# A change to a kernel

A Trainium2 kernel in raw Bass. Each change is traced through the code before it is run; then its result is given, and at the end why.

## The inputs

From the reference program:

~~~python
D_MODEL = 1024
BATCH = 1
SEQ = 512
DEPTH = 1
CHUNK = 64
Q_BLOCK = 128
CONV_DIM = D_MODEL // 2
CONV_WIDTH = 3
N_HEADS = 8
NOPE_DIM = 64
ROPE_DIM = 32
V_DIM = 64
Q_LORA = 384
KV_LORA = 256
ROPE_THETA = 10000.0
D_FF = 2816
PLE_DIM = 256
EPS = 1e-6
QK_DIM = NOPE_DIM + ROPE_DIM
SPLIT_SIZES = (CONV_DIM, CONV_DIM, CONV_DIM, Q_LORA, KV_LORA, ROPE_DIM, D_MODEL, D_MODEL)
N_IN = CONV_DIM * 3 + Q_LORA + KV_LORA + ROPE_DIM + 2 * D_MODEL
DEPTH_2 = 2
N_MIXERS = 3
EXPAND = 2
D_INNER = EXPAND * D_MODEL
GLA_HEADS = 4
GLA_DK = D_MODEL // GLA_HEADS
GLA_DV = D_INNER // GLA_HEADS
GLA_RANK = 16
GLA_GATE_NORM = 16.0
GLA_CHUNK = 64
DSA_HEADS = 16
DSA_HEAD_DIM = D_INNER // DSA_HEADS
IDX_HEADS = 8
IDX_DIM = 64
TOPK_MAX = 256
ATTN_SCALE = DSA_HEAD_DIM ** -0.5
INDEX_SCALE = (IDX_HEADS ** -0.5) * (IDX_DIM ** -0.5)
CONV_WIDTH_2 = 31
ROPE_THETA_2 = 500000.0
DSA_ROT_DIM = DSA_HEAD_DIM // 4
IDX_ROT_DIM = IDX_DIM // 4
ALPHA = (2 * DEPTH_2) ** 0.25
NORM_EPS = 1e-5
def setup_inputs(seed=0):
    out = dict(first_inputs(seed))
    for name, value in second_inputs(seed + 1).items():
        if name != "x":
            out[name + "_2"] = value
    return out
def setup_inputs(seed=0):
    import zlib
    import numpy as np
    out = dict(_drawn_inputs(seed))
    spreads = {}
    factors = {'g_q_lat': 8.0,
     'g_kv_lat': 7.359,
     'b_ffn_conv': 7.149,
     'gla_b_a_2': 7.194,
     'gla_gn_g_2': 8.0}
    for name, (base, spread) in spreads.items():
        noise = np.random.default_rng([zlib.crc32(name.encode()), seed]).standard_normal(out[name].shape)
        drawn = base * np.exp(spread * noise) if base else spread * noise
        out[name] = __import__('jax').numpy.asarray(drawn.astype(out[name].dtype))
    for name, factor in factors.items():
        out[name] = (out[name] * factor).astype(out[name].dtype)
    return out
~~~

## The kernel

This version passes the check below. Parts that the changes do not touch are left out, as marked.

~~~python
import numpy as np
from contextlib import ExitStack
import concourse.bass as bass
from concourse import mybir
F32 = mybir.dt.float32
F32R = mybir.dt.float32r
I32 = mybir.dt.int32
U32 = mybir.dt.uint32
ACT = mybir.ActivationFunctionType
ALU = mybir.AluOpType
P = 128
T = 512
# ... lines 13 to 20 left out
JF = DFF // P
HJ = JF // 2
# ... lines 23 to 39 left out
EARLY_HALF, LATE_HALF = slice(0, T // 2), slice(T // 2, T)
SEVEN = 7
STAGES = [("lat", 6), ("attn", NH - 2 + 3 * JC + 2), ("mix", 3 * KD), ("wo", KD), ("res1", 1),
          ("up0", 2 * HJ), ("down0", 12), ("up1", 2 * HJ), ("down1", 12),
# ... lines 44 to 158 left out
def build(nc, ins, out):
    ctx = ExitStack()
    with ctx:
# ... lines 162 to 214 left out
        f_hi, f_lo = pair(0, HJ)
# ... lines 216 to 238 left out
        def seven_tokens(t, k):
            x = ((op_hi[:, k], op_lo[:, k]) if t == 0 else (op_hi[:, 4 + k], op_lo[:, 4 + k]) if t in (3, 5) else
                 (apart_hi[:, k], apart_lo[:, k]) if t in (1, 4) else (mixed_hi[:, k], mixed_lo[:, k]))
            some = LATE_HALF if t in (4, 5, 6) else EARLY_HALF
# ... lines 243 to 249 left out
        def kept_late(m):
            return fx[:, 8, LATE_HALF if m % 2 else EARLY_HALF]
# ... lines 252 to 261 left out
        down_third_hi = half_tiles(r2, 22, 2)
        down_mixed_hi, down_mixed_lo = whole_tiles(r2, 28, 4), whole_tiles(area, 4, 4)
        def down_third_lo(k):
            return (spare_mask, spare_reset)[k // 2][:, LATE_HALF if k % 2 else EARLY_HALF]
# ... lines 266 to 281 left out
        def down_tokens(t, k):
            if t == 4:
                return down_third_hi[:, k], down_third_lo(k)
            x = (f_hi[:, k], f_lo[:, k]) if t in (0, 1) else (f_hi[:, 4 + k], f_lo[:, 4 + k]) if t in (3, 5) else (down_mixed_hi[:, k], down_mixed_lo[:, k])
            some = LATE_HALF if t in (1, 5, 6) else EARLY_HALF
# ... lines 287 to 289 left out
        def down_kept_late(g):
            return fx[:, 4, LATE_HALF if g % 2 else EARLY_HALF]
# ... lines 292 to 295 left out
        def down_apart_tokens(k):
            return ps[2 * (k % 2)]
        def down_mixed_tokens(k):
            return ps[2 * (k % 2) + 1]
        PAIRS = KD // 2
# ... lines 301 to 404 left out
        S = {}
# ... lines 406 to 428 left out
        stage("tmix", 1,
              ["e0", "l0", "y0", "e1", "l1", "y1", "apart0", "mixed0", "e2", "y2", "l2", "apart1", "mixed1", "e3", "y3", "l3", "apart2", "mixed2", "apart3", "mixed3"],
              sum([[f"t{n}{x[1]}" for n in (3, 1, 2, 4)] if x[0] == "t" else [f"lapart{x[1]}", f"lmixed{x[1]}"] for x in TOKEN_ORDER], []),
# ... lines 432 to 450 left out
        for half in (0, 1):
            stage(f"up{half}", HJ, ["g0", "ge", "v0", "hi"],
# ... lines 453 to 457 left out
            late = 5 - half
            stage(f"tdown{half}", 1, [x for i in range(HJ) for x in (
                      ([f"{n}{i - late - 1}" for n in ("first", "third", "mixed")] if 0 <= i - late - 1 < 4 else [])
                      + ([f"x{i}"] if i < 4 else [f"y{i - 4}"] if i < 8 else []) + ([f"l{i - late}"] if 0 <= i - late < 4 else []))],
                  [x for i in range(HJ) for x in (
                      ([f"l{n}{i - late - 1}" for n in ("first", "third", "mixed")] if 0 <= i - late - 1 < 4 else [])
                      + ([f"t{n}{i - late}" for n in (3, 1, 2, 4)] if 0 <= i - late < 4 else []))], [])
# ... lines 465 to 549 left out
        def ple_stage(name, t):
            first = ["g0", "g1", "hi0", "g2", "hi1", "t0", "g3", "hi2", "t1", "hi3", "t2", "t3"]
            late = [x for m in range(4, KD) for x in (f"g{m}", f"hi{m}", f"t{m}")]
            if t:
                stage(name, 1, first + late,
# ... lines 555 to 628 left out
        def _(sp):
# ... lines 630 to 696 left out
            early, late = C0["mla_bias"], C0["inv_freq"]
            sp.dma_start(cst[:, 0:early], ins["consts"][:, 0:early]).then_inc(cst_in, 16)
            sp.dma_start(cst[:, late:], ins["consts"][:, late:]).then_inc(cst_in, 16)
# ... lines 700 to 703 left out
            sp.dma_start(cst[:, early:late], ins["consts"][:, early:late]).then_inc(cst_rest, 16)
# ... lines 705 to 967 left out
        def _(pe):
# ... lines 969 to 1232 left out
            def gate_pair(m):
                both, early, late = both_bank[:, EARLY_HALF], apart_bank[:, EARLY_HALF], apart_bank[:, LATE_HALF]
                seven(m, 0, both, start=True)
                seven(m, 1, late, start=True)
# ... lines 1237 to 1242 left out
                seven(m, 5, late, stop=True)
# ... lines 1244 to 1267 left out
            early, late = [(k, k) for k in range(KD - 1)], [(KD - 1, KD - 1)]
# ... lines 1269 to 1274 left out
            blocks(ps[0][:, :], u % 2, late, mix_hi, mix_lo, start=False).then_inc(unit_done, 1)
            blocks(ps[1][:, :], (u + 1) % 2, early[2:] + late, mix_hi, mix_lo, start=False).then_inc(unit_done, 1)
# ... lines 1277 to 1337 left out
            for half in (0, 1):
# ... lines 1339 to 1341 left out
                if half:
# ... lines 1343 to 1348 left out
                    with pe.Fori(0, (HJ - 1) // 2) as i:
# ... lines 1350 to 1354 left out
                else:
# ... lines 1356 to 1360 left out
                    for blk in range(4, HJ):
# ... lines 1362 to 1368 left out
                pe.wait_ge(up_d.sem, up_d.at("lo", HJ - 2))
# ... lines 1370 to 1385 left out
                def down_rest(g, out, first, start):
                    for k in range(3):
                        if g == PAIRS * half and first == 0 and k == 2:
                            pe.wait_ge(up_d.sem, up_d.at("lo", HJ - 1))
# ... lines 1390 to 1395 left out
                for j in DOWN:
                    g = PAIRS * half + j
                    both, early, late = down_both[:, EARLY_HALF], down_apart[:, EARLY_HALF], down_apart[:, LATE_HALF]
# ... lines 1399 to 1403 left out
                    down_seven(g, 1, late, start=True)
# ... lines 1405 to 1410 left out
                    down_seven(g, 5, late)
# ... lines 1412 to 1676 left out
            def ln_blockwise(u0, name):
                a, d = S[name]["act"], S[name]["dve"]
                n = len(ln_tiles(name))
                late = [(n - 2) % 3, (n - 1) % 3]
                columns = [3 - sum(late), 3, *late]
                for c in range(4):
                    s = (u0 + c) % 2
                    pe.wait_ge(split_ready, u0 + c + 1)
                    for kk in range(2):
                        k = 2 * c + kk
                        pe.wait_ge(a.sem, a.at(f"hi{k}"))
                        for m in columns:
                            if k == 0 and m in late:
                                pe.wait_ge(a.sem, a.at(f"e{6 + late.index(m)}"))
# ... lines 1691 to 1928 left out
        def _(act):
# ... lines 1930 to 2110 left out
            ta, td, tz = enter(act, "act", "tmix", (), "attn")
            load_p(ins["p"])
            def tokens_in(j):
                if j >= 2:
                    act.wait_ge(td.sem, td.at(f"t4{j - 2}"))
                ta.done(act.activation(upper_early(j), h[:, j, EARLY_HALF], ACT.Copy, scale=gcol("g_mix_pre", j)), f"e{j}")
            def tokens_late(j):
                if j != 1:
                    act.wait_ge(*((d.sem, d.at("gb0")), None, (td.sem, td.at("lmixed0")), (d.sem, d.at("gb1")))[j])
                ta.done(act.activation(apart_tokens(j)[:, EARLY_HALF], h[:, j, LATE_HALF], ACT.Copy, scale=gcol("g_mix_pre", j)), f"l{j}")
            def tokens_lower(j):
                ta.done(act.activation(lower_tokens(j), h[:, 4 + j], ACT.Copy, scale=gcol("g_mix_pre", 4 + j)), f"y{j}")
            def tokens_high(j):
                for x, ready, o, src in (("apart", "t2", apart_hi[:, j], apart_tokens(j)), ("mixed", "t4", mixed_hi[:, j], mixed_tokens(j))):
                    act.wait_ge(td.sem, td.at(f"{ready}{j}"))
                    hi(ta, f"{x}{j}", o, src[:, :])
# ... lines 2127 to 2133 left out
            def seven_high(m, t):
# ... lines 2135 to 2141 left out
                elif first:
                    act.wait_ge(td.sem, td.total)
# ... lines 2144 to 2170 left out
            for m in GATED:
# ... lines 2172 to 2184 left out
                seven_kept("k2", m, 2, kept_both[:, LATE_HALF], both)
                mixed_high(m - 2)
                seven_kept("k5", m, 3, kept_late(m), apart_bank[:, LATE_HALF])
# ... lines 2188 to 2237 left out
            for half in (0, 1):
                name = f"up{half}"
                a, d, z = enter(act, "act", name, after="down0" if half else "res1")
                ta, td, tz = enter(act, "act", f"tdown{half}", (), "down0" if half else "res1")
                down_a, late, base = S[f"down{half}"]["act"], 5 - half, PAIRS * half
                def down_tokens_high(k):
                    for x, ready, o, src in (("first", "t2", f_hi[:, k, LATE_HALF], down_apart_tokens(k)[:, EARLY_HALF]),
                                             ("third", "t2", down_third_hi[:, k], down_apart_tokens(k)[:, LATE_HALF]),
                                             ("mixed", "t4", down_mixed_hi[:, k], down_mixed_tokens(k)[:, :])):
                        act.wait_ge(td.sem, td.at(f"{ready}{k}"))
                        hi(ta, f"{x}{k}", o, src)
                def down_seven_high(g, t):
                    if t in (0, 1):
                        act.wait_ge(*(down_product(g - 1, 4 + t) if g > base else (unit_done, down_unit(base) - 1)))
# ... lines 2252 to 2255 left out
                    elif g > base:
                        act.wait_ge(*down_product(g - 1, 6 if t == 2 else 3))
                    else:
                        act.wait_ge(td.sem, td.total)
# ... lines 2260 to 2266 left out
                def ffn_conv(i, n, banks):
                    x, blk = "gv"[n], i + (half * HJ + n * JF)
                    act.wait_ge(d.sem, d.at(x, i))
                    if n and i:
                        act.wait_ge(d.sem, d.at("pr", i - 1))
                    a.done(act.activation(fx[:, 5 + n, :], ps[banks + n][:, :], ACT.Identity, bias=gcol("b_ffn_conv", blk),
                                          scale=gcol("conv_ffn_w", blk + 4 * JF)), f"{x}0")
                    if n == 0:
                        act.wait_ge(d.sem, d.at("g2", i))
                        a.done(act.activation(ps[banks][:, :], fx[:, 5, :], ACT.Gelu_apprx_tanh), "ge")
                def down_kept_in(name, g, t, o, x):
                    act.wait_ge(*down_product(g, t))
                    down_a.done(act.activation(o, x, ACT.Copy), f"{name}{g - base}")
                def ffn_high(i, banks):
                    act.wait_ge(d.sem, d.at("pr", i))
                    if i < 8:
                        o, name = (down_upper(i), f"x{i}") if i < 4 else (down_lower(i - 4), f"y{i - 4}")
                        if i >= 6:
                            act.wait_ge(td.sem, td.at(f"t4{i - 6}"))
                        ta.done(act.activation(o, ps[banks + 1][:, :], ACT.Copy), name)
                    hi(a, "hi", f_hi[:, i], ps[banks + 1][:, :])
                for i in range(HJ):
                    banks = up_bank(half, i)
                    if 0 <= i - late - 1 < 4:
                        down_tokens_high(i - late - 1)
                    if i == HJ - 1:
                        for t in range(4):
                            down_seven_high(base, t)
                    ffn_conv(i, 0, banks)
                    if i == HJ - 1:
                        enter(act, "act", f"down{half}", (), f"tdown{half}")
                        down_kept_in("k1", base, 0, down_kept[:, EARLY_HALF], down_both[:, EARLY_HALF])
                    ffn_conv(i, 1, banks)
                    if i < HJ - 1:
                        ffn_high(i, banks)
                    if 0 <= i - late < 4:
                        k = i - late
                        if k >= 2:
                            act.wait_ge(td.sem, td.at(f"lmixed{k - 2}"))
                        ta.done(act.activation(down_apart_tokens(k)[:, EARLY_HALF], down_upper(k)[:, LATE_HALF], ACT.Copy), f"l{k}")
# ... lines 2307 to 2314 left out
                down_seven_high(base, 4)
                for j in DOWN:
                    g = base + j
# ... lines 2318 to 2321 left out
                    down_kept_in("k2", g, 2, down_kept[:, LATE_HALF], down_both[:, EARLY_HALF])
# ... lines 2323 to 2326 left out
                    down_kept_in("k5", g, 3, down_kept_late(g), down_apart[:, LATE_HALF])
                    if j == 0:
                        act.wait_ge(up_d.sem, up_d.at("pr", HJ - 1))
                        hi(up_a, "hi", f_hi[:, HJ - 1], ps[5][:, :])
# ... lines 2331 to 2750 left out
        def _(dve):
            def lo(steps, name, o, src, high):
                steps.done(dve.tensor_tensor(o, src, high.bitcast(F32), ALU.subtract), name)
# ... lines 2754 to 2759 left out
            def sync(steps, name, i=0):
                dve.wait_ge(steps.sem, steps.at(name, i))
# ... lines 2762 to 3076 left out
            ta, td, tz = enter(dve, "dve", "tmix", (), "attn")
            def gate_scaled(m, ready_a, ready_b):
                banks = (apart_bank, both_bank) if m != 1 else (ps[4], ps[5])
                for g, x, bank, ready in zip("ab", gate_tiles(m), banks, (ready_a, ready_b)):
# ... lines 3081 to 3094 left out
            def tokens_mixed(j):
                early, lower, apart, mixed = upper_early(j), lower_tokens(j), apart_tokens(j), mixed_tokens(j)
                sync(ta, f"y{j}")
                sync(ta, f"l{j}")
                td.done(dve.tensor_tensor(apart[:, LATE_HALF], lower[:, LATE_HALF], apart[:, EARLY_HALF], ALU.subtract), f"t3{j}")
                td.done(dve.tensor_tensor(apart[:, EARLY_HALF], apart[:, EARLY_HALF], early, ALU.subtract), f"t1{j}")
                sync(td, f"t1{j}")
                td.done(dve.tensor_tensor(mixed[:, EARLY_HALF], apart[:, LATE_HALF], early, ALU.add), f"t2{j}")
                sync(td, f"t2{j}")
                td.done(dve.tensor_tensor(mixed[:, LATE_HALF], lower[:, EARLY_HALF], mixed[:, EARLY_HALF], ALU.subtract), f"t4{j}")
            def tokens_low(j):
                for x, o_lo, src, o_hi in (("apart", apart_lo[:, j], apart_tokens(j), apart_hi[:, j]), ("mixed", mixed_lo[:, j], mixed_tokens(j), mixed_hi[:, j])):
                    sync(ta, f"{x}{j}")
                    lo(td, f"l{x}{j}", o_lo, src[:, :], o_hi)
            def seven_sum(m, n):
                before = parts_before(m, 4)
                if n == 0 and m == GATED[0]:
                    sync(td, "lmixed3")
# ... lines 3113 to 3134 left out
            for m in GATED:
                seven_sum(m, 0)
                seven_sum(m, 1)
                if m > GATED[0]:
                    gate_scaled(m - 1, (d.sem, d.at(f"g{m - 1}")), product_done(m - 1, 6))
                seven_low(m, 1)
                seven_sum(m, 2)
                seven_low(m, 2)
                seven_sum(m, 3)
                seven_low(m, 4)
                mix_both(m - 2)
                seven_low(m, 5)
                dve.wait_ge(*product_done(m, 4))
                sync(a, f"k5{m}")
                add(d, f"u{m}", both_bank[:, LATE_HALF], both_bank[:, EARLY_HALF], kept_late(m))
                mix_low(m - 2)
                dve.wait_ge(*product_done(m, 5))
                sync(a, f"k2{m}")
                add(d, f"g{m}", apart_bank[:, :], apart_bank[:, :], kept_both)
            mix_both(KD - 2)
            mix_low(KD - 2)
            gate_scaled(KD - 1, (d.sem, d.at(f"g{KD - 1}")), product_done(KD - 1, 6))
            mix_both(KD - 1)
            mix_low(KD - 1)
            def split_p(a, d, o_hi=p_hi, o_lo=p_lo, raws=p_raw):
                for n in range(2):
                    sync(a, f"ph{n}")
                    lo(d, f"pl{n}", o_lo[:, n], raws[n], o_hi[:, n])
            a, d, z = enter(dve, "dve", "wo")
            d.done(dve.tensor_copy(ones_r, ones), "ones")
            split_p(a, d, p_early_hi, p_early_lo)
            for m in range(1, KD):
                sync(a, f"sq{m}")
                if m > 1:
                    sync(d, f"v{m - 1}")
                add(d, f"v{m}", ps[7][:, :] if m < KD - 1 else acc, sqs(m), sqs(0) if m == 1 else ps[7][:, :])
            a, d, z = enter(dve, "dve", "res1", ())
            def res1_sum(m):
                if m >= 2:
                    sync(a, f"sq{m - 2}")
                stt(d, f"sc{m}", res_tile(m), fbuf[:, m], gcol("g_mix_post", m), ps[6][:, :], ALU.mult, ALU.mult)
                sync(d, f"sc{m}")
                add(d, f"h{m}", res_tile(m), res_tile(m), h[:, m])
            def res1_low(m):
                sync(a, f"hi{m}")
                stt(d, f"lo{m}", op_lo[:, m], res_tile(m), gcol("g_ffn_pre", m), op_hi[:, m].bitcast(F32), ALU.mult, ALU.subtract)
            def res1_squares(m):
                sync(a, f"sq{m}")
                if m > 1:
                    sync(d, f"w{m - 1}")
                add(d, f"w{m}", ps[5][:, :] if m < KD - 1 else acc, sqs(m), sqs(0) if m == 1 else ps[5][:, :])
            sync(a, "sqrt")
            d.done(dve.reciprocal(ln_column(4), ln_column(4)), "rs")
            sync(z, "root")
            for m in range(0, KD, 2):
                res1_sum(m)
                res1_sum(m + 1)
                res1_low(m)
                res1_low(m + 1)
                if m > 2:
                    res1_squares(m - 2)
                if m:
                    res1_squares(m - 1)
            res1_squares(KD - 2)
            res1_squares(KD - 1)
            sync(a, "sqrt2")
            d.done(dve.reciprocal(row_column(6), ln_column(3)), "rs2")
            sync(d, "rs2")
            row_high(d, "2", row_column(6))
            row_low(d, "2", row_column(6))
            row_rows(d, z, "2", "res1", 6)
            for half in (0, 1):
                name = f"up{half}"
                a, d, z = enter(dve, "dve", name, after="down0" if half else "res1")
                ta, td, tz = enter(dve, "dve", f"tdown{half}", (), "down0" if half else "res1")
                late, base = 5 - half, PAIRS * half
                def down_tokens_mixed(k):
                    upper, lower, apart, mixed = down_upper(k), down_lower(k), down_apart_tokens(k), down_mixed_tokens(k)
                    sync(ta, f"l{k}")
                    td.done(dve.tensor_tensor(apart[:, LATE_HALF], lower[:, LATE_HALF], apart[:, EARLY_HALF], ALU.subtract), f"t3{k}")
                    td.done(dve.tensor_tensor(apart[:, EARLY_HALF], apart[:, EARLY_HALF], upper[:, EARLY_HALF], ALU.subtract), f"t1{k}")
                    sync(td, f"t1{k}")
# ... lines 3217 to 3228 stand in the diff
                        dve.wait_ge(*gate_landed(down_unit(g) + 1))
                        dve.wait_ge(lower_in, 16 * (g + 1))
                        if g == base:
                            dve.wait_ge(td.sem, td.total)
                    elif n == 1:
                        dve.wait_ge(down_sum, 4 * g + 1)
                    if g or n >= 2:
                        dve.wait_ge(down_low, 4 * g + n - 2 + 1 if n >= 2 else 4 * g)
                    o, x, y = ((ps[2], down_quarter(g, 1, 0), down_quarter(g, 1, 1)), (ps[3], ps[2][:, :], down_quarter(g, 0, 0)),
                               (ps[2], down_quarter(g, 0, 0), down_quarter(g, 1, 0)), (ps[3], down_quarter(g, 0, 1), ps[3][:, :]))[n]
                    dve.tensor_tensor(o[:, :], x, y, ALU.subtract if n else ALU.add).then_inc(down_sum, 1)
                def down_seven_low(g, t):
                    hi, lo = down_flat(g, t)
                    dve.wait_ge(down_hi, SEVEN * g + t + 1)
                    dve.tensor_tensor(lo, down_source(g, t), hi.bitcast(F32), ALU.subtract).then_inc(down_low, 1)
                def ffn_scaled(i, n, banks):
                    dve.wait_ge(unit_done, U0[name] + (4 if half == 0 and i < 2 else 2 * i + n + 1))
                    mul(d, "gv"[n], ps[banks + n][:, :], ps[banks + n][:, :], rs)
                def ffn_conv(i, n, banks):
                    x, c, y = "gv"[n], ps[banks + n], fx[:, 5 + n, :]
                    blk = i + (half * HJ + n * JF)
                    sync(a, f"{x}0", i)
                    stt(d, f"{x}1", y[:, 1:T], c[:, 0:T - 1], gcol("conv_ffn_w", blk + 2 * JF), y[:, 1:T], ALU.mult, ALU.add)
                    sync(d, f"{x}1", i)
                    stt(d, f"{x}2", y[:, 2:T], c[:, 0:T - 2], gcol("conv_ffn_w", blk), y[:, 2:T], ALU.mult, ALU.add)
                def ffn_product(i, banks):
                    sync(d, "v2", i)
                    sync(a, "ge", i)
                    mul(d, "pr", ps[banks + 1][:, :], ps[banks][:, :], fx[:, 6, :])
                def ffn_low(i, banks):
                    sync(a, "hi", i)
                    lo(d, "lo", f_lo[:, i], ps[banks + 1][:, :], f_hi[:, i])
                for i in range(HJ):
                    banks = up_bank(half, i)
                    if i == HJ - 1:
                        down_seven_sum(base, 0)
                        down_seven_sum(base, 1)
# ... lines 3266 to 3284 stand in the diff
                    ra, rd, rz = enter(dve, "dve", "rope", (), "up0")
                    pos, magic = ps[4][:, :], 1.5 * 2 ** 23
                def rope_angles():
                    rd.done(dve.tensor_copy(pos, rope_cos[:, 1].bitcast(I32)), "pos")
                    sync(rd, "pos")
                    for n in range(2):
                        rd.done(dve.tensor_scalar(later_angle(n), pos, const("inv_freq")[:, 1 + n:2 + n], None, ALU.mult), f"ang{n}")
                    for n in range(2):
                        sync(rd, f"ang{n}")
                        rd.done(dve.tensor_scalar(later_turns(n), later_angle(n), 1.0 / (2 * np.pi), magic, ALU.mult, ALU.add), f"turn{n}")
                def rope_reduced(step):
                    for n in range(2):
                        sync(rd, f"red{step}{n}" if step else f"whole{n}")
                        stt(rd, f"red{step + 1}{n}", later_angle(n), later_turns(n), -TURN[step], later_angle(n), ALU.mult, ALU.add)
                def rope_whole():
                    for n in range(2):
                        sync(rd, f"turn{n}")
                        rd.done(dve.tensor_scalar(later_turns(n), later_turns(n), magic, None, ALU.subtract), f"whole{n}")
                    rope_reduced(0)
                def rope_clipped():
                    rope_reduced(2)
                    for n in range(2):
                        sync(rd, f"red3{n}")
                        rd.done(dve.tensor_scalar(later_angle(n), later_angle(n), PI, -PI, ALU.min, ALU.max), f"clip{n}")
                def rope_signed():
                    for n in range(2):
                        sync(ra, f"abs{n}")
                        rd.done(dve.tensor_scalar(later_turns(n), later_turns(n), -1.0, np.pi / 2, ALU.mult, ALU.add), f"quarter{n}")
                    for n in range(2):
                        sync(ra, f"sin{n}")
                        rd.done(dve.tensor_scalar(rope_sin[:, 1 + n, :], rope_sin[:, 1 + n, :], const("sign")[:, 1 + n:2 + n], None, ALU.mult), f"sin{n}")
                    split_p(ra, rd)
                name = f"down{half}"
                a, d, z = enter(dve, "dve", name, after=f"up{half}")
                def down_squares(m):
                    sync(a, f"sq{m}")
                    if m > 1:
                        sync(d, f"v{m - 1}")
                    add(d, f"v{m}", ps[6][:, :] if m < KD - 1 else acc, sqs(m), sqs(0) if m == 1 else ps[6][:, :])
                def down_tail_sum(g):
                    m = 2 * (g - base) + 1
                    dve.wait_ge(unit_done, down_unit(g) + 3)
                    sync(d, f"e{m}")
                    add(d, f"f{m}", fbuf[:, m], fbuf[:, m], down_tail[:, :])
                for j in DOWN:
                    g = base + j
                    if j:
                        down_seven_sum(g, 3)
                        down_seven_low(g, 4)
                        down_tail_sum(g - 1)
                        down_seven_low(g, 5)
                        if half:
                            if j > 1:
                                down_squares(2 * j - 2)
                            down_squares(2 * j - 1)
                    dve.wait_ge(*down_product(g, 4))
                    sync(a, f"k5{j}")
                    add(d, f"u{j}", down_both[:, LATE_HALF], down_both[:, EARLY_HALF], down_kept_late(g))
                    if j < DOWN[-1]:
                        down_seven_sum(g + 1, 0)
                        down_seven_sum(g + 1, 1)
                    if half == 0 and j == 0:
                        rope_angles()
                    elif half == 0 and j == 1:
                        rope_whole()
                    elif half == 0 and j == 2:
                        rope_reduced(1)
                    elif half == 0:
                        rope_clipped()
                    dve.wait_ge(down_first, g + 1)
                    sync(a, f"k2{j}")
                    if half:
                        add(d, f"g{j}", down_apart[:, :], down_apart[:, :], down_kept)
                        sync(d, f"g{j}")
                        add(d, f"f{2 * j}", fbuf[:, 2 * j], fbuf[:, 2 * j], down_apart[:, :])
                        dve.wait_ge(*down_product(g, 6))
                        add(d, f"e{2 * j + 1}", fbuf[:, 2 * j + 1], fbuf[:, 2 * j + 1], down_both[:, :])
                    else:
                        add(d, f"f{2 * j}", fbuf[:, 2 * j], down_apart[:, :], down_kept)
                        dve.wait_ge(*down_product(g, 6))
                        d.done(dve.tensor_copy(fbuf[:, 2 * j + 1], down_both[:, :]), f"e{2 * j + 1}")
                    if j < DOWN[-1]:
                        down_seven_low(g + 1, 1)
                        down_seven_sum(g + 1, 2)
                        down_seven_low(g + 1, 2)
                down_tail_sum(base + DOWN[-1])
# ... lines 3371 to 3884 left out
def weight_units(a):
# ... lines 3886 to 3938 left out
    for half in range(2):
        first = half * HJ
# ... lines 3941 to 3943 left out
        for j in range(first, (half + 1) * HJ):
            put(col(w, j * P))
            put(col(w, DFF + j * P))
        down = a["w_ffn_down"][0][half * HJ * P:(half + 1) * HJ * P]
# ... lines 3948 to 4046 left out
~~~

## The check

Each version is built for the chip and then run in the instruction-level simulator with its race detector on. The run must end, and the outputs must be finite and agree with the reference within bounds. A version can fail by a data race, a semaphore race, a deadlock, NaN or inf, wrong values, a read of memory that it has not written, or a refusal by the build. The simulator fills memory that was never written with NaN and refuses most reads of bytes that still belong to an earlier tile.

## Change 1, to the kernel above

~~~diff
--- before.py
+++ after.py
@@ -3217,12 +3217,14 @@
                     td.done(dve.tensor_tensor(mixed[:, EARLY_HALF], apart[:, LATE_HALF], upper[:, EARLY_HALF], ALU.add), f"t2{k}")
                     sync(td, f"t2{k}")
                     td.done(dve.tensor_tensor(mixed[:, LATE_HALF], lower[:, EARLY_HALF], mixed[:, EARLY_HALF], ALU.subtract), f"t4{k}")
-                def down_tokens_low(k):
+                def down_apart_low(k):
+                    sync(ta, f"third{k}")
                     for x, o_lo, src, o_hi in (("first", f_lo[:, k, LATE_HALF], down_apart_tokens(k)[:, EARLY_HALF], f_hi[:, k, LATE_HALF]),
-                                               ("third", down_third_lo(k), down_apart_tokens(k)[:, LATE_HALF], down_third_hi[:, k]),
-                                               ("mixed", down_mixed_lo[:, k], down_mixed_tokens(k)[:, :], down_mixed_hi[:, k])):
-                        sync(ta, f"{x}{k}")
+                                               ("third", down_third_lo(k), down_apart_tokens(k)[:, LATE_HALF], down_third_hi[:, k])):
                         lo(td, f"l{x}{k}", o_lo, src, o_hi)
+                def down_mixed_low(k):
+                    sync(ta, f"mixed{k}")
+                    lo(td, f"lmixed{k}", down_mixed_lo[:, k], down_mixed_tokens(k)[:, :], down_mixed_hi[:, k])
                 def down_seven_sum(g, n):
                     if n == 0:
                         dve.wait_ge(*gate_landed(down_unit(g)))
@@ -3266,19 +3268,22 @@
                         down_seven_low(base, 1)
                         down_seven_sum(base, 2)
                         down_seven_low(base, 2)
-                    for n in range(2):
-                        ffn_scaled(i, n, banks)
-                        if n and i == HJ - 1:
-                            down_seven_sum(base, 3)
-                        ffn_conv(i, n, banks)
+                    ffn_scaled(i, 0, banks)
+                    if 0 <= i - late - 1 < 4:
+                        down_apart_low(i - late - 1)
+                    ffn_conv(i, 0, banks)
+                    ffn_scaled(i, 1, banks)
+                    if 0 <= i - late - 1 < 4:
+                        down_mixed_low(i - late - 1)
+                    elif i == HJ - 1:
+                        down_seven_sum(base, 3)
+                    ffn_conv(i, 1, banks)
                     if i == HJ - 1:
                         down_seven_low(base, 4)
                     ffn_product(i, banks)
                     if i == HJ - 1:
                         down_seven_low(base, 5)
                     ffn_low(i, banks)
-                    if 0 <= i - late - 1 < 4:
-                        down_tokens_low(i - late - 1)
                     if 0 <= i - late < 4:
                         down_tokens_mixed(i - late)
                 if half == 0:
~~~

### Trace

1. The diff, in order.
 - Hunk 1 splits `down_tokens_low(k)` in two. `down_apart_low(k)` does one `sync(ta, f"third{k}")`, then the subtractions `lfirst` (into `f_lo[:, k, LATE_HALF]`) and `lthird` (into `down_third_lo(k)`), both reading bank `ps[2 * (k % 2)]`. `down_mixed_low(k)` syncs on `mixed{k}` and does `lmixed` from `ps[2 * (k % 2) + 1]` into `down_mixed_lo[:, k]`. The sync on `first{k}` goes.
 - Hunk 2a unrolls the `for n in range(2)` loop, with `down_apart_low` between `ffn_scaled(i, 0, banks)` and `ffn_conv(i, 0, banks)`.
 - Hunk 2b puts `down_mixed_low` after `ffn_scaled(i, 1, banks)`, and makes `down_seven_sum(base, 3)` an `elif`.
 - Hunk 2c drops the old call after `ffn_low`.

2. The constants: DFF is 2816, so `JF = DFF // P` is 22 and `HJ` is 11. `late = 5 - half` is 5 for half 0 and 4 for half 1. The condition `0 <= i - late - 1 < 4` therefore holds for i = 6..9 in half 0 and i = 5..8 in half 1. The last trip is i = 10.

3. Does the `elif i == HJ - 1` ever lose `down_seven_sum(base, 3)`? At i = 10, `i - late - 1` is 4 in half 0 and 5 in half 1, both outside the range. The branch is reached, and the sum stands after `ffn_scaled(10, 1)` and before `ffn_conv(10, 1)`, the same place as in the old loop, where `if n and i == HJ - 1` stood between the two calls. The `down_sum` sequence is unchanged.

4. Does the declared step order still match? The tdown stage's DVE list gives, per i, `lfirst`, `lthird`, `lmixed` of k = i-late-1, then `t3 t1 t2 t4` of i-late. For half 0, i = 7: the list gives lfirst1, lthird1, lmixed1, then t32, t12, t22, t42. The new code issues lfirst1 and lthird1 after `g`, lmixed1 after `v`, and `down_tokens_mixed(2)` at the end. The `td` order is identical. Between them come `d` steps, which belong to the up stage. The `d` order (g, g1, g2, v, v1, v2, pr, lo) is also unchanged.

5. Is the removed sync on `first{k}` covered? ACT's `down_tokens_high` issues first, third, mixed through `hi(ta, ...)`, in that order, and the tdown stage's ACT list puts them in the same order. ACT's queue is strict FIFO, as the Trainium skill's PSUM page states, and the increments come with completion. The threshold for `third{k}` is one above that for `first{k}` on the same counter, so it cannot be met until both are in. The `f_hi[:, k, LATE_HALF]` that `lfirst` reads is thus written.

6. Can DVE now wait for something that ACT does only after DVE moves on? Trip i = 6, half 0: DVE issues `g` of trip 6, then waits for third0. ACT's trip 6 begins with `down_tokens_high(0)`, before `ffn_conv(6, 0, banks)`. It needs `t20` and `t40`, which DVE issued at the end of trip 5 in `down_tokens_mixed(0)`. The work ACT must finish first belongs to trip 5: `pr` of 5 for `ffn_high`, and `l0`. DVE has issued pr and lo of trip 5 by then. So third0 and mixed0 arrive without needing anything of DVE's trip 6. ACT then waits for `g` of 6, already issued. No cycle.

7. The middle and last trips. At i = 8, half 0, k = 2 for the lows. ACT's end-of-trip `l3` waits for `lmixed1`, issued in DVE's trip 7. At i = 9, k = 3, and `i - late` is 4, so no token remains. Half 1 at i = 5, k = 0: ACT needs `t40`, from DVE's trip 4, where i-late is 0. At i = 8, k = 3 closes the set. `td.total` is met before `down_seven_sum(base, 0)` at i = 10, so `if g == base: dve.wait_ge(td.sem, td.total)` does not stall for ever.

8. Do the moved reads meet another engine in the same bank? The skill's PSUM page says two engines on one bank and quadrant at once collide, reads included. For k = 1 the apart reads are in `ps[2]`, and DVE starts only after third1 is complete, when ACT's next access is mixed1 in `ps[3]`. The old code could begin `lfirst` while ACT was reading the third part of that same bank, so the new wait is stricter. `lmixed1` reads `ps[3]` after `mixed1`, ACT's last read there. The l-token that ACT writes in the same trip goes to `ps[2 * (k % 2)]` with k one higher, the other even bank, which is `ps[0]` here.

9. Could ACT's `l{k+2}` overwrite the apart bank before `lthird{k}` has read it? ACT waits for `lmixed{k}`, and DVE issues lmixed after lfirst and lthird on its strict FIFO queue, on the same counter. That closes the reuse. DVE's own `t3{k+2}` follows the same order through `sync(ta, f"l{k}")`.

10. The up banks come from `up_bank`, whose body is left out. The matmuls of the coming unit may run under the moved reads, yet the lows of a trip and the matmuls of the trip after it already overlapped in time, since in the up loop DVE waits for PE only in `ffn_scaled`. The visible last trip uses `ps[5]` as `banks + 1`, matching banks 4 and 5. The tokens occupy 0 to 3 through trip 9 either way.

11. Do the earlier writes land on bytes still in use? `f_lo[:, k]` was written whole by `ffn_low(k)` six trips earlier (five in half 1) on the same engine. In half 1 the `down_third_lo` and `down_mixed_lo` tiles were read by PE in down0. DVE has by then passed `ffn_scaled(5, 0)`, a wait for up1's unit 11, and in down0 its `down_tail_sum` waited for `down_unit(g) + 3`. The skill's tensor page says matmuls complete in program order, so those reads are over. In half 0 the wait at i = 6 is unit 13; the earlier life of the spare tiles is left out, and no printed line uses them between units 13 and 14.

12. Does `ffn_conv` lose an order through the insertion? `ffn_conv(i, 0)` still begins with `sync(a, f"{x}0", i)`. The inserted subtractions touch neither `ps[banks]` nor `fx[:, 5 + n]`. Operands keep their shapes, half a row for the apart parts and a full row for mixed, so legality is as in the old lines.

13. Weighing: the merged wait is implied by a monotone counter, the step order is kept, and no wait cycle appears. The riskiest new access is `lfirst{k}` reading `ps[2 * (k % 2)]` in mid-trip; `sync(ta, f"third{k}")` closes it on the read side and `td.at(f"lmixed{k - 2}")` on the reuse side. What stays open is the left-out bank and tile maps. The forecast is a pass.

Verdict before the run: it passes the check (chance of passing: 93 in 100).

### Result

The version passed the check.

## Why change 1 passed

A near version failed with a data race:

~~~text
PsumBankConflict: PSUM bank conflict (core 0): DVE READ(bank0) and the earlier Activation READ(bank0) both use PSUM bank 0, partitions 0-31, and nothing orders them: the earlier instruction is Activation instruction #367 and engine DVE is only synchronized with Activation instructions through #366.
Prior Instruction I-11766 : ACT Activation wait:S[dve_tdown0]>=31 out=[dt.float32r@r2_set+11264:[[16384, 128], [1, 256]]] in=[dt.float32@bank0_set+256:[[512, 128], [1, 256]], 0, 1, 0] func=ActivationFunctionType.Copy  update:S[act_tdown0]++1
[cut]
~~~

From that version to this one:

~~~diff
--- before.py
+++ after.py
@@ -3219,7 +3219,7 @@
                     td.done(dve.tensor_tensor(mixed[:, LATE_HALF], lower[:, EARLY_HALF], mixed[:, EARLY_HALF], ALU.subtract), f"t4{k}")
                 def down_apart_low(k):
+                    sync(ta, f"third{k}")
                     for x, o_lo, src, o_hi in (("first", f_lo[:, k, LATE_HALF], down_apart_tokens(k)[:, EARLY_HALF], f_hi[:, k, LATE_HALF]),
                                                ("third", down_third_lo(k), down_apart_tokens(k)[:, LATE_HALF], down_third_hi[:, k])):
-                        sync(ta, f"{x}{k}")
                         lo(td, f"l{x}{k}", o_lo, src, o_hi)
                 def down_mixed_low(k):
~~~

The weakest place is `lfirst`, now issued between `ffn_scaled(i, 0, banks)` and `ffn_conv(i, 0, banks)`. `down_tokens_high` reads one bank twice on ACT: its first half for `first{k}`, then its second half for `third{k}`. `sync(ta, f"third{k}")` before the loop holds DVE until both reads are complete. ACT's FIFO queue makes `first{k}` complete by then.

The near version synced on `first{k}` before `lfirst`, leaving ACT's read for `third{k}` unordered with it. Its message names an ACT Copy from `bank0_set+256`, the second half of `ps[0]`, into `r2_set+11264`. That is 22 × 512, the start of `half_tiles(r2, 22, 2)`, so the Copy is third0. The DVE instruction is not printed; likely it is `lfirst0`, synchronized only through #366, which is likely first0.

The deciding rule is in the message: two engines on one PSUM bank and partitions 0-31 need an order, even for two reads. The Trainium skill's PSUM page agrees that such reads collide, disjoint columns included.

The old kernel also synced per part, but its call came after `ffn_low`, whose `sync(a, "hi", i)` waits for an ACT instruction issued after all three parts.

On a chip. No chip run of this version is shown, and a pass in the simulator leaves that open.

The trace in hindsight. The forecast was right. Step 8 decided it: `lfirst` and `lthird` read the even bank only after third is complete.

Step 8 is false in "The old code could begin `lfirst` while ACT was reading the third part of that same bank". `ffn_low` came first, and its `sync(a, "hi", i)` follows `down_tokens_high` on ACT's FIFO queue, so the old code was ordered; the moved call lost that wait.

Steps 10 and 11 rested on left-out lines, `up_bank` and the earlier life of the spare tiles. The pass settles those doubts for the simulator.

To carry over. When reads of a PSUM bank move earlier on one engine, find which unrelated wait had ordered them after the other engine's last access to that bank. If both touch the same bank and quadrant, the new place must be ordered after that last access, as by a wait that covers it, even if both only read and their columns are disjoint.
